# HGRN2 intra-chunk levels batched into three runs with in-place scaled operands, sample-state update merged into one step, and the interleave tables redrawn

A Trainium2 kernel in Tile, reviewed for correctness before it was run.

## The reference

~~~python
import math
import jax, jax.numpy as jnp
from jax import lax
import numpy as np
D_MODEL = 1024
BATCH = 1
SEQ = 512
DEPTH = 1
DEC_BATCH = 8
DEC_SEQ = 4
PAST_LEN = 4096
PAGE_SIZE = 128
HG_HEADS = 4
HG_DK = 128
HG_DV = 128
HG_CHUNK = 64
MLA_HEADS = 4
QK_NOPE = 128
QK_ROPE = 64
V_DIM = 128
Q_LORA = 768
KV_LORA = 256
ROPE_THETA = 10000.0
Q_BLOCK = 128
D_FF = 2816
EPS = 1e-6
HG_KW = HG_HEADS * HG_DK
HG_WIDTH = HG_HEADS * HG_DV
MLA_WIDTH = MLA_HEADS * V_DIM
MIX_WIDTH = HG_WIDTH + MLA_WIDTH
IN_SIZES = (HG_KW, HG_KW, HG_WIDTH, HG_WIDTH, Q_LORA, KV_LORA, QK_ROPE)
IN_WIDTH = sum(IN_SIZES)
IN_OFFSETS = [int(v) for v in np.cumsum(IN_SIZES)[:-1]]
N_NORMS = 6
kernel_name = "hymba_hgrn2_mla_macaron_step"
def rmsnorm(x, g):
    xf = x.astype(jnp.float32)
    y = xf * lax.rsqrt(jnp.mean(xf * xf, axis=-1, keepdims=True) + EPS)
    return (y * g.astype(jnp.float32)).astype(x.dtype)
def rope(x, pos):
    half = x.shape[-1] // 2
    inv = ROPE_THETA ** (-jnp.arange(half, dtype=jnp.float32) / half)
    ang = pos.astype(jnp.float32)[:, None] * inv[None, :]
    cos = jnp.cos(ang)[:, None, :]
    sin = jnp.sin(ang)[:, None, :]
    xf = x.astype(jnp.float32)
    x1, x2 = xf[..., :half], xf[..., half:]
    out = jnp.concatenate([x1 * cos - x2 * sin, x1 * sin + x2 * cos], axis=-1)
    return out.astype(x.dtype)
def swiglu(x, wg, wu, wd):
    return (jax.nn.silu(x @ wg) * (x @ wu)) @ wd
def hgrn2_chunked(q, k, v, logf, s0):
    B, L, H, DK = q.shape
    DV = v.shape[-1]
    C = math.gcd(L, HG_CHUNK)
    n = L // C
    def chunks(a):
        return a.astype(jnp.float32).reshape(B, n, C, H, a.shape[-1]).transpose(1, 0, 3, 2, 4)
    tril = jnp.tril(jnp.ones((C, C), dtype=bool))
    def step(S, inp):
        qc, kc, vc, gc = inp
        b = jnp.cumsum(gc, axis=-2)
        diff = b[..., :, None, :] - b[..., None, :, :]
        decay = jnp.exp(jnp.where(tril[:, :, None], diff, -jnp.inf))
        A = jnp.einsum('bhtsk,bhsk->bhts', decay * qc[..., :, None, :], kc)
        o = jnp.einsum('bhts,bhsv->bhtv', A, vc) + jnp.einsum('bhtk,bhkv->bhtv', qc * jnp.exp(b), S)
        bl = b[..., -1:, :]
        S_new = jnp.exp(bl[..., 0, :])[..., None] * S + jnp.einsum('bhsk,bhsv->bhkv', kc * jnp.exp(bl - b), vc)
        return S_new, o
    S_fin, o = lax.scan(step, s0.astype(jnp.float32), (chunks(q), chunks(k), chunks(v), chunks(logf)))
    o = o.transpose(1, 0, 3, 2, 4).reshape(B, L, H, DV)
    return o.astype(v.dtype), S_fin.astype(s0.dtype)
def mla_attend(q_lat, q_rope, c_kv, k_rope, q_pos, k_pos):
    B, T = q_lat.shape[:2]
    blk = math.gcd(T, Q_BLOCK)
    nb = T // blk
    scale = 1.0 / math.sqrt(QK_NOPE + QK_ROPE)
    def blocks(a):
        return jnp.moveaxis(a.reshape(B, nb, blk, *a.shape[2:]), 1, 0)
    def one(args):
        ql, qr, qp = args
        s = (jnp.einsum('bqhr,bsr->bhqs', ql, c_kv) + jnp.einsum('bqhd,bsd->bhqs', qr, k_rope)).astype(jnp.float32) * scale
        s = jnp.where(k_pos[None, None, None, :] <= qp[None, None, :, None], s, -jnp.inf)
        p = jax.nn.softmax(s, axis=-1).astype(c_kv.dtype)
        return jnp.einsum('bhqs,bsr->bqhr', p, c_kv)
    out = lax.map(one, (blocks(q_lat), blocks(q_rope), q_pos.reshape(nb, blk)))
    return jnp.moveaxis(out, 0, 1).reshape(q_lat.shape)
def mixer(u, pos, past_ckv, past_kr, past_pos, s0, lb, w_in, q_norm_g, w_q_up, kv_norm_g, w_kv_up, hg_norm_g, w_out):
    B, T, _ = u.shape
    z = u @ w_in
    hq, hf, hi, hg, cq, ckv, kr = jnp.split(z, IN_OFFSETS, axis=-1)
    f = lb + (1.0 - lb) * jax.nn.sigmoid(hf.astype(jnp.float32))
    logf = jnp.log(f)
    k = 1.0 - f
    q = jax.nn.silu(hq)
    heads = lambda a, d: a.reshape(B, T, HG_HEADS, d)
    o_h, s_fin = hgrn2_chunked(heads(q, HG_DK), heads(k, HG_DK), heads(hi, HG_DV), heads(logf, HG_DK), s0)
    o_h = rmsnorm(o_h, hg_norm_g) * jax.nn.silu(heads(hg, HG_DV))
    cq = rmsnorm(cq, q_norm_g)
    qh = jnp.einsum('btc,chd->bthd', cq, w_q_up)
    q_nope = qh[..., :QK_NOPE]
    q_r = rope(qh[..., QK_NOPE:], pos)
    c_kv = rmsnorm(ckv, kv_norm_g)
    k_r = rope(kr[:, :, None, :], pos)[:, :, 0, :]
    w_uk = w_kv_up[..., :QK_NOPE]
    w_uv = w_kv_up[..., QK_NOPE:]
    q_lat = jnp.einsum('bthd,rhd->bthr', q_nope, w_uk)
    keys_c = jnp.concatenate([past_ckv, c_kv], axis=1)
    keys_r = jnp.concatenate([past_kr, k_r], axis=1)
    k_pos = jnp.concatenate([past_pos, pos])
    o_lat = mla_attend(q_lat, q_r, keys_c, keys_r, pos, k_pos)
    o_m = jnp.einsum('bthr,rhv->bthv', o_lat, w_uv)
    o = jnp.concatenate([o_h.reshape(B, T, HG_WIDTH), o_m.reshape(B, T, MLA_WIDTH)], axis=-1)
    return o @ w_out, c_kv, k_r, s_fin
def layer(h, pos, past_ckv, past_kr, past_pos, s0, lb, norm_g, wg, wu, wd,
          w_in, q_norm_g, w_q_up, kv_norm_g, w_kv_up, hg_norm_g, w_out):
    h = h + 0.5 * rmsnorm(swiglu(rmsnorm(h, norm_g[0]), wg[0], wu[0], wd[0]), norm_g[1])
    m, c_kv, k_r, s_fin = mixer(rmsnorm(h, norm_g[2]), pos, past_ckv, past_kr, past_pos, s0, lb,
                                w_in, q_norm_g, w_q_up, kv_norm_g, w_kv_up, hg_norm_g, w_out)
    h = h + rmsnorm(m, norm_g[3])
    h = h + 0.5 * rmsnorm(swiglu(rmsnorm(h, norm_g[4]), wg[1], wu[1], wd[1]), norm_g[5])
    return h, c_kv, k_r, s_fin
def setup_inputs(seed: int = 0) -> dict:
    key = jax.random.key(seed)
    ks = jax.random.split(key, 20)
    n_pages = PAST_LEN // PAGE_SIZE
    n_used = DEC_BATCH * n_pages
    n_pool = (5 * n_used) // 4
    nrm = lambda k, shape, s: jax.random.normal(k, shape, dtype=jnp.float32) * s
    page_table = jax.random.permutation(ks[5], n_pool)[:n_used].reshape(DEC_BATCH, n_pages).astype(jnp.int32)
    return {
        "x_prompt": nrm(ks[0], (BATCH, SEQ, D_MODEL), 1.0),
        "x_sample": nrm(ks[1], (DEC_BATCH, DEC_SEQ, D_MODEL), 1.0),
        "cache_kv_latent": nrm(ks[2], (DEPTH, n_pool, PAGE_SIZE, KV_LORA), 1.0),
        "cache_k_rope": nrm(ks[3], (DEPTH, n_pool, PAGE_SIZE, QK_ROPE), 1.0),
        "state_hgrn": nrm(ks[4], (DEPTH, DEC_BATCH, HG_HEADS, HG_DK, HG_DV), 0.5),
        "page_table": page_table,
        "hgrn_lb_logits": nrm(ks[6], (DEPTH + 1, HG_KW), 0.5),
        "norm_g": 1.0 + nrm(ks[7], (DEPTH, N_NORMS, D_MODEL), 0.1),
        "w_ffn_gate": nrm(ks[8], (DEPTH, 2, D_MODEL, D_FF), D_MODEL ** -0.5),
        "w_ffn_up": nrm(ks[9], (DEPTH, 2, D_MODEL, D_FF), D_MODEL ** -0.5),
        "w_ffn_down": nrm(ks[10], (DEPTH, 2, D_FF, D_MODEL), D_FF ** -0.5),
        "w_in": nrm(ks[11], (DEPTH, D_MODEL, IN_WIDTH), D_MODEL ** -0.5),
        "q_norm_g": 1.0 + nrm(ks[12], (DEPTH, Q_LORA), 0.1),
        "w_q_up": nrm(ks[13], (DEPTH, Q_LORA, MLA_HEADS, QK_NOPE + QK_ROPE), Q_LORA ** -0.5),
        "kv_norm_g": 1.0 + nrm(ks[14], (DEPTH, KV_LORA), 0.1),
        "w_kv_up": nrm(ks[15], (DEPTH, KV_LORA, MLA_HEADS, QK_NOPE + V_DIM), KV_LORA ** -0.5),
        "hg_norm_g": 1.0 + nrm(ks[16], (DEPTH, HG_DV), 0.1),
        "w_out": nrm(ks[17], (DEPTH, MIX_WIDTH, D_MODEL), MIX_WIDTH ** -0.5),
    }
def reference(x_prompt, x_sample, cache_kv_latent, cache_k_rope, state_hgrn, page_table,
              hgrn_lb_logits, norm_g, w_ffn_gate, w_ffn_up, w_ffn_down, w_in, q_norm_g, w_q_up,
              kv_norm_g, w_kv_up, hg_norm_g, w_out):
    Bp, Tp, _ = x_prompt.shape
    Bs, Ts, _ = x_sample.shape
    past_len = page_table.shape[1] * cache_kv_latent.shape[2]
    pos_p = jnp.arange(Tp, dtype=jnp.int32)
    pos_s = past_len + jnp.arange(Ts, dtype=jnp.int32)
    past_pos_s = jnp.arange(past_len, dtype=jnp.int32)
    empty_pos = jnp.zeros((0,), dtype=jnp.int32)
    lb_all = jnp.cumsum(jax.nn.softmax(hgrn_lb_logits.astype(jnp.float32), axis=0), axis=0)
    hp, hs = x_prompt, x_sample
    ckv_p, kr_p, st_p, ckv_s, kr_s, st_s = [], [], [], [], [], []
    for l in range(DEPTH):
        w = (lb_all[l], norm_g[l], w_ffn_gate[l], w_ffn_up[l], w_ffn_down[l], w_in[l], q_norm_g[l],
             w_q_up[l], kv_norm_g[l], w_kv_up[l], hg_norm_g[l], w_out[l])
        hp, c1, r1, s1 = layer(hp, pos_p,
                               jnp.zeros((Bp, 0, KV_LORA), hp.dtype), jnp.zeros((Bp, 0, QK_ROPE), hp.dtype),
                               empty_pos, jnp.zeros((Bp, HG_HEADS, HG_DK, HG_DV), hp.dtype), *w)
        past_c = cache_kv_latent[l][page_table].reshape(Bs, past_len, KV_LORA)
        past_r = cache_k_rope[l][page_table].reshape(Bs, past_len, QK_ROPE)
        hs, c2, r2, s2 = layer(hs, pos_s, past_c, past_r, past_pos_s, state_hgrn[l], *w)
        ckv_p.append(c1); kr_p.append(r1); st_p.append(s1)
        ckv_s.append(c2); kr_s.append(r2); st_s.append(s2)
    return (hp, hs, jnp.stack(ckv_p), jnp.stack(kr_p), jnp.stack(st_p),
            jnp.stack(ckv_s), jnp.stack(kr_s), jnp.stack(st_s))
_drawn_inputs = setup_inputs
def setup_inputs(seed=0):
    import zlib
    import numpy as np
    out = dict(_drawn_inputs(seed))
    spreads = {}
    factors = {'cache_k_rope': 3.51, 'q_norm_g': 3.498}
    for name, (base, spread) in spreads.items():
        noise = np.random.default_rng([zlib.crc32(name.encode()), seed]).standard_normal(out[name].shape)
        drawn = base * np.exp(spread * noise) if base else spread * noise
        out[name] = __import__('jax').numpy.asarray(drawn.astype(out[name].dtype))
    for name, factor in factors.items():
        out[name] = (out[name] * factor).astype(out[name].dtype)
    return out
~~~

## The kernel before

This version passed the check below.

Parts that the change does not touch are left out, as marked.

~~~python
import numpy as np
from contextlib import nullcontext, ExitStack, contextmanager
import concourse.bass as bass
import concourse.tile as tile
from concourse import mybir
from concourse._compat import with_exitstack
F32 = mybir.dt.float32
F32R = mybir.dt.float32r
BF16 = mybir.dt.bfloat16
I32 = mybir.dt.int32
U8 = mybir.dt.uint8
AF = mybir.ActivationFunctionType
ALU = mybir.AluOpType
AX = mybir.AxisListType
P = 128
D = 1024
KD = D // P
TP = 512
NB = 8
NT = 4
TS = NB * NT
T = TP + TS
HS = (256, T - 256)
HM = max(HS)
W2 = T // 2
WARM = 2
PACE = 0.75
DFF = 2816
NF = DFF // P
FCH = (((0, 6), (6, 6), (12, 6), (18, 4)), ((0, 6), (6, 6), (12, 5), (17, 5)))
NH = 4
R = 256
RD = 64
QL = 768
KQ = QL // P
PAST = 4096
PAGE = 128
NPG = PAST // PAGE
ROWS = 8
NBLK = PAST * NB // (P * ROWS)
EPS = 1e-6
SCALE = 1.0 / float(np.sqrt(192.0))
NEG = -1e30
STAG = 5
PJ = (0, 0, 0, 0, 4, 4, 2, 1)
DP = 6
LAG, BEG = 2, 0
PJ0, LOOK = 4, 1
W1 = (5, 7)
NPS, PRT = {"ps": 2, "po": 1, "pm": 1, "acc": 4}, "ps"
CYC = ("ps", "po", "ps", "pm")
W0 = 0
JOBS = (0, 1, 2, 6, 7, 8, 3, 4, 5)
CQ, NST = (0, 0, 0, 3, 1), 3
FILL = (13, (7, 8, 9), (1, 2, 3, 4), 4)
PTB, PEB, QNB = 2, 3, 1
LEP, LXP, EB, XB = (), (), 2, 2
PAT = (2, 2, 2, 2, 2, 2, 2, 3, 4, 2, 2, 3, 2)
PATL = (2, 1, 2, 1, 2, 1, 2, 2, 3, 1, 1, 2, 1)
NW, WX = 2, 2
NDEC = 100
JS = ((8, 9), (0, 1), (2, 3), (4, 5), (6, 7))
KHB = 3
LEVELS = (32, 16, 8, 4, 2, 1)
CH = 64
C_ID, C_COS, C_SIN, C_RST, C_CAUS, C_NEW, C_VB, C_P8, C_S4, C_SL = np.cumsum([0, 128, T, T, T, 128, TS, 2, 1, 32]).tolist()
C_SH = C_SL + 16
C_W = C_SH + 2 * TS
V_QG, V_KVG, V_HGG, V_LB = 48, 54, 56, 57
V_N = 65
def _constants():
    cf = np.zeros((P, C_W), np.float32)
    p = np.arange(P)
    cf[:, C_ID : C_ID + P] = np.eye(P, dtype=np.float32)
    pos = np.concatenate([np.arange(TP), PAST + np.tile(np.arange(NT), NB)]).astype(np.float32)
    half = RD // 2
    inv = np.power(np.float32(10000.0), -np.arange(half, dtype=np.float32) / np.float32(half)).astype(np.float32)
    ang = pos[None, :] * inv[p % half][:, None]
    cf[:, C_COS : C_COS + T] = np.cos(ang)
    cf[:, C_SIN : C_SIN + T] = np.sin(ang) * np.where(p % RD < half, -1.0, 1.0)[:, None]
    t = np.arange(T)
    cf[:, C_RST : C_RST + T] = np.where(t < TP, t % CH != 0, t % NT != 0)[None, :]
    cf[:, C_CAUS : C_CAUS + P] = np.where(p[None, :] <= p[:, None], 0.0, NEG)
    qb, qt = p // (NT * NH), (p // NH) % NT
    s = np.arange(TS)
    ok = (s[None, :] // NT == qb[:, None]) & (s[None, :] % NT <= qt[:, None])
    cf[:, C_NEW : C_NEW + TS] = np.where(ok, 0.0, NEG)
    cf[:, C_VB : C_VB + 2] = p[:, None] % TS // NT == 2 * (p[:, None] // TS) + np.arange(2)[None, :]
    for r in range(2):
        cf[:, C_SH + r * TS : C_SH + (r + 1) * TS] = (p[:, None] % TS == s[None, :]) & (s[None, :] // NT == 4 * r + p[:, None] // TS)
    cf[:, C_P8] = p % 16
    cf[:, C_S4 : C_S4 + 32] = p[:, None] % 32 == np.arange(32)[None, :]
    cf[:, C_SL : C_SL + 16] = p[:, None] % 16 == np.arange(16)[None, :]
    cm = np.zeros((P, len(LEVELS) + 1, CH), np.float32)
    pc, tc_ = p % CH, np.arange(CH)
    for i, m in enumerate(LEVELS):
        cm[:, i] = (pc[:, None] // (2 * m) == tc_[None, :] // (2 * m)) & (pc[:, None] // m % 2 == 0) & (tc_[None, :] // m % 2 == 1)
    cm[:, len(LEVELS)] = pc[:, None] == tc_[None, :]
    return cf, cm
@with_exitstack
# ... lines 101 to 105 left out
):
    nc = tc.nc
    sb = ctx.enter_context(tc.tile_pool(name="sb", bufs=1))
    act = ctx.enter_context(tc.tile_pool(name="act", bufs=1))
    pp = ctx.enter_context(tc.tile_pool(name="pp", bufs=1, space=bass.MemoryType.PSUM))
    dr = ctx.enter_context(tc.tile_pool(name="dr", bufs=1, space=bass.MemoryType.DRAM))
    cur = [sb]
    nc.scalar.preload_act_table_set("natural_log_exp_and_others")
    halves = (slice(0, HS[0]), slice(HS[0], T))
    even = (slice(0, W2), slice(W2, T))
    BOTH = (0, 1)
    def mk(shape, dt, tag, bufs=1, pool=None):
        return (pool or cur[-1]).tile(shape, dt, name=tag, tag=tag, bufs=bufs)
    @contextmanager
    def scope(name):
        with tc.tile_pool(name=name, bufs=1, reuse_waits="tile") as p_:
            cur.append(p_)
            yield p_
            cur.pop()
    turns = [0]
    def ps(name, tag="ps", own=False):
# ... lines 127 to 129 left out
        return pp.tile([P, 512], F32, name=name, tag=tag, bufs=NPS[tag])
    def f32(ap):
        return ap.bitcast(F32)
    def actslot(name, x, dt=F32, shape=None, n=None):
        return mk(shape or [P, KD, n or HS[x]], dt, name + "ab"[x], pool=act)
    ident = mk([P, P], F32, "ident")
    h = [None, None]
    def hslices(lo, n, parts=halves):
        out = []
        for x in BOTH:
            o = parts[x].start
            a, b = max(lo, o), min(lo + n, parts[x].stop)
            if a < b:
                out.append((x, slice(a - o, b - o), slice(a - lo, b - lo)))
        return out
    def gcol(j):
        return gv[:, j : j + 1]
    def split(hi, lo, src, eng=None):
        nc.scalar.copy(hi, src)
        (eng or nc.vector).tensor_tensor(lo, src, f32(hi), op=ALU.subtract)
    def tmp(tag, n, bufs=2, pool=sb):
        return mk([P, HM], F32, tag, bufs, pool=pool)[:, :n]
    def sumsq(srcs, eng=None):
        n = srcs[0].shape[-1]
        acc = tmp("ssq", n)
        for k, s in enumerate(srcs):
            if k == 0:
                nc.scalar.activation(acc, s, AF.Square)
            else:
                q = tmp("sq1", n)
                nc.scalar.activation(q, s, AF.Square)
                (eng or nc.vector).tensor_tensor(acc, acc, q, op=ALU.add)
        return allsum(acc)
    def allsum(acc):
# ... lines 164 to 167 left out
    def rstd(out, ss, n, r=None):
        t = tmp("rs_t", out.shape[-1])
        if r is None:
            nc.scalar.activation(t, ss, AF.Ln, scale=1.0 / n, bias=epst)
            return nc.scalar.activation(out, t, AF.Exp, scale=-0.5)
        else:
            nc.vector.tensor_tensor(t, r, r, op=ALU.mult)
            nc.vector.scalar_tensor_tensor(t, ss, 1.0 / n, t, op0=ALU.mult, op1=ALU.mult)
            nc.scalar.activation(t, t, AF.Ln, scale=1.0, bias=epst)
            nc.scalar.activation(t, t, AF.Exp, scale=-0.5)
            nc.vector.tensor_tensor(out, t, r, op=ALU.mult)
    def scaled_split(hi, lo, src, g):
        nc.scalar.mul(hi, src, g)
        nc.vector.scalar_tensor_tensor(lo, src, g, f32(hi), op0=ALU.mult, op1=ALU.subtract)
    def parted_u(norm, x):
        n = h[x].shape[-1]
        u = actslot("uh", x, F32R, n=n), actslot("ul", x, F32R, n=n), tmp("rn" + "ab"[x], n, 1)
        def part(ks):
            for k in ks:
                scaled_split(u[0][:, k], u[1][:, k], h[x][:, k], gcol(norm * 8 + k))
        return u, part
# ... lines 189 to 197 left out
    def weight(srcs, kt, staged=False, home=None):
# ... lines 199 to 209 left out
        else:
            wh, wl = home
        n = P // len(srcs)
        for i, s in enumerate(srcs):
            nc.sync.dma_start(w[:, :kt, i * n : (i + 1) * n], s)
        with tc.issue_after(behind[1].ins) if behind[1] is not None else nullcontext():
            nc.scalar.copy(wh[:, :kt], w[:, :kt])
        nc.vector.tensor_tensor(wl[:, :kt], w[:, :kt], f32(wh[:, :kt]), op=ALU.subtract)
        return wh, wl, kt
    def mm3(out, pairs):
        n = 0
        last = 3 * len(pairs) - 1
        for (ah, al), (bh, bl) in pairs:
            for a, b in ((ah, bh), (ah, bl), (al, bh)):
# ... lines 224 to 231 left out
    def gemm_q(wt, act_, step=2):
# ... lines 233 to 235 left out
        for k in range(kt):
            if k and k % step == 0:
                yield
            for i, (a, b) in enumerate(((wh, act_[0]), (wh, act_[1]), (wl, act_[0]))):
                nc.tensor.matmul(acc[:, :n], a[:, k], b[:, k], start=k + i == 0, stop=k == kt - 1 and i == 2)
        return acc[:, :n]
    def gemm_2(wts, act_):
        kt = wts[0][2]
        n = act_[0].shape[-1]
        accs = [ps("acc", "acc")[:, :n] for _ in wts]
        for ks in (range(kt - 1), (kt - 1,)):
            for (wh, wl, _), acc in zip(wts, accs):
                for k in ks:
                    for i, (a, b) in enumerate(((wh, act_[0]), (wh, act_[1]), (wl, act_[0]))):
                        nc.tensor.matmul(acc, a[:, k], b[:, k], start=k + i == 0, stop=k == kt - 1 and i == 2)
# ... lines 251 to 369 left out
    sp = sst.enter_context(tc.tile_pool(name="str", bufs=1, side="right", reuse_waits="tile"))
    UB = [[actslot(n, x, F32R, n=W2) for n in ("uh", "ul")] for x in BOTH]
# ... lines 372 to 376 left out
    def raw_pair(src, f):
        return [raw(src, f + i) for i in range(2)]
    def parts(pair, ks):
        return [t[:, ks] for t in pair]
    lo4, hi4 = slice(0, 4), slice(4, 8)
# ... lines 382 to 394 left out
    def ucol(x, k):
        return [t[:, k % 4] for t in ((B11, B21), (U4, B22))[x][k // 4]]
    def classic(ws, C, x, col=ucol, r=None):
        for i in range(2):
            acc = ps("acc", "acc")[:, :W2]
# ... lines 400 to 485 left out
    U = [None, None]
    hsp = dr.tile([P, KD, T], F32, name="hsp", tag="hsp")
# ... lines 488 to 491 left out
    with scope("ffn0") as pool:
# ... lines 493 to 522 left out
        def seven(w, C, mid=None):
            w1, w2 = w
            S = mk([P, 2, 4, P], F32, "S", 2)
# ... lines 526 to 539 left out
            X, Y, Z = ps("X", "acc")[:, :W2], ps("Y", "acc")[:, :W2], ps("Z")[:, :W2]
# ... lines 541 to 585 left out
        for j in range(NF // 2):
            if j:
                late = G, V
            G, V = (c[:, j % 2] for c in Cq)
# ... lines 590 to 600 left out
            if j:
                H = [mk([P, 2, 2, W2], F32R, n, 3) for n in ("hh", "hl")]
# ... lines 603 to 616 left out
        H = [mk([P, 2, 2, W2], F32R, n, 3) for n in ("hh", "hl")]
        for i in range(2):
            gated(H, G, V, i)
        hs.append(H)
        f0, nf = NF - 6, 6
        if True:
            if True:
                sst.close()
                st = stg.enter_context(tc.tile_pool(name="st", bufs=1, side="right", reuse_waits="tile"))
                h = [actslot("h", x, n=W2) for x in BOTH]
                sacc = {x: tmp("ssm" + "ab"[x], W2, 1, pool) for x in BOTH}
            for grp in ((0, 1), (2,), tuple(range(KD - STAG, KD))):
# ... lines 629 to 632 left out
                accs = {}
                def lastdown(x, d, ks):
                    if (x, d) not in accs:
                        accs[x, d] = ps("acc", "acc")[:, :W2]
                    for k in ks:
                        for n, (p, q) in enumerate(((0, 0), (0, 1), (1, 0))):
                            nc.tensor.matmul(accs[x, d], wts[d][p][:, k], hs[k // 2][q][:, k % 2, x], start=k + n == 0, stop=k == nf - 1 and n == 2)
                late = grp[0] == 0
# ... lines 641 to 644 left out
                for x in BOTH:
                    for d in grp:
                        lastdown(x, d, range(4 if late else 0, nf))
                        acc = accs[x, d]
                        nc.vector.tensor_tensor(mT[x][:, d], mT[x][:, d], acc, op=ALU.add)
                        scale_sq(sacc[x], mT[x], d, gq, 1)
                    if staged:
                        ends.append(post(x, mT[x], sacc[x], None, to_mix))
                        next(ends[-1])
        wcnt[0] += 1
        first_w = []
        for n, i in enumerate(JOBS[:NST]):
            first_w.append(weight([wcols(w_in, 0, KD, 2048 + i * P)], KD, True))
            if n == 0:
                nc.sync.dma_start(h[1], x_t[1])
# ... lines 660 to 662 left out
        for x in BOTH:
            nc.sync.dma_start(hsp[:, :, even[x]], h[x])
    oT = [actslot("m", x) for x in BOTH]
    u4 = {}
    def fetch(x, slot, src):
        h[x] = mk([P, KD, HS[x]], F32, slot, pool=dK if slot == "q0" else act)
        nc.sync.dma_start(h[x], src)
    dK = ctx.enter_context(tc.tile_pool(name="dk", bufs=1))
# ... lines 671 to 674 left out
    def project(x, nxt=None):
# ... lines 676 to 678 left out
        for k in range(KD):
            split(oh[:, k], ol[:, k], oT[x][:, k])
        yield
        mT = actslot("m", x)
# ... lines 683 to 689 left out
    with scope("mix") as mx_:
# ... lines 691 to 699 left out
        def cq(j, a, x):
# ... lines 701 to 703 left out
            if j:
                nc.vector.tensor_tensor(s_q[x], s_q[x], q, op=ALU.add)
        def kvz(j, a, x):
            nc.scalar.copy(zkv[:, j, even[x]], a)
# ... lines 708 to 715 left out
        def some(n):
            for i in [i for _, i in zip(range(n), jobs)]:
                srcs, ev, j = job(i)
                w = weight(srcs, KD)
# ... lines 720 to 730 left out
        for k in range(KD):
            for z, (w, _, _) in zip(zx, first):
                for n, (a, b) in enumerate(((0, 0), (0, 1), (1, 0))):
                    nc.tensor.matmul(z, w[a][:, k], U[1][b][:, k], start=k + n == 0, stop=k == KD - 1 and n == 2)
        for z, (w, ev, j) in zip(zx, first):
            ev(j, z, 1)
        for x in BOTH:
            rstd_u(U[x], x)
        stg.close()
        def rope(dst, src):
# ... lines 741 to 745 left out
            nc.vector.tensor_tensor(dst, src, cosT, op=ALU.mult)
            nc.vector.tensor_tensor(dst, dst, sw, op=ALU.add)
        def hgrn(hd):
            def zcol(z, off):
                w = weight([wcols(w_in, 0, KD, off + hd * P)], KD)
                for x, hs in enumerate(even):
                    a = yield from gemm_q(w, U[x])
                    nc.vector.tensor_tensor(z[:, hs], a, U[x][2], op=ALU.mult)
                    if x == 0:
                        yield
            H = {}
            def four(out, t):
                for g in range(0, P, TS):
                    nc.tensor.matmul(out[g : g + TS, :P], t[:, TP:], ident, start=True, stop=True, skip_group_check=True)
            def pre():
                q = mk([P, T], F32, "g_q", 2)
# ... lines 762 to 770 left out
                sigmoid(f, k)
                nc.vector.tensor_scalar(out=f, in0=f, scalar1=lb1[:, hd : hd + 1], scalar2=lb[:, hd : hd + 1], op0=ALU.mult, op1=ALU.add)
                nc.vector.tensor_scalar(out=k, in0=f, scalar1=-1.0, scalar2=1.0, op0=ALU.mult, op1=ALU.add)
                nc.scalar.activation(f, f, AF.Ln)
                nc.vector.tensor_tensor_scan(b, rst, f, 0.0, op0=ALU.mult, op1=ALU.add)
                yield
                v = mk([P, T], F32, "g_f", 2)
                yield from zcol(v, 1024)
                vn = mk([P, 4, P], F32, "g_vn", 2)
                tp = ps("tp")
                for c in range(4):
                    nc.tensor.transpose(tp[:, c * P : (c + 1) * P], v[:, c * P : (c + 1) * P], ident)
                nc.scalar.copy(vn, tp.rearrange("p (c d) -> p c d", c=4))
                tp = ps("tp")
                four(tp, v)
                vs = mk([P, P], F32, "g_vs", 2)
                nc.scalar.copy(vs, tp[:, :P])
                yield
                gt = gx[:, 2 * (hd % 2) + 1]
                yield from zcol(gt, 1536)
                sg = mk([P, T], F32, "g_sg")
                sigmoid(sg, gt)
                nc.vector.tensor_tensor(gt, gt, sg, op=ALU.mult)
                H.update(q=q, k=k, b=b, vn=vn, vs=vs, gt=gt)
                yield
            def chunks():
                for c in range(4):
                    for e in range(2):
                        yield c, e, slice(e * CH, (e + 1) * CH), slice((2 * c + e) * CH, (2 * c + e + 1) * CH)
            def levels():
                q, k, b = H["q"], H["k"], H["b"]
                A = mk([P, 4, CH], F32, "g_A")
                As = mk([TS, TS], F32, "g_As")
                nc.gpsimd.memset(A, 0.0)
                nc.gpsimd.memset(As, 0.0)
                for l, m in enumerate(LEVELS + (0,)):
                    if m:
                        n = (T if m <= 2 else TP) // (2 * m)
                        E = mk([P, T], F32, "g_E", EB)
                        X = mk([P, T], F32, "g_X", XB)
                        def v4(t):
                            return t[:, : n * 2 * m].rearrange("p (n t m) -> p n t m", t=2, m=m)
                        c_ = v4(b)[:, :, 0, m - 1 : m].broadcast_to([P, n, m])
                        eng = nc.gpsimd if m in LEP else nc.vector
                        eng.tensor_tensor(v4(E)[:, :, 0], c_, v4(b)[:, :, 0], op=ALU.subtract)
                        eng.tensor_tensor(v4(E)[:, :, 1], v4(b)[:, :, 1], c_, op=ALU.subtract)
                        nc.scalar.activation(E[:, : n * 2 * m], E[:, : n * 2 * m], AF.Exp)
                        eng = nc.gpsimd if m in LXP else nc.vector
                        eng.tensor_tensor(v4(X)[:, :, 0], v4(k)[:, :, 0], v4(E)[:, :, 0], op=ALU.mult)
                        eng.tensor_tensor(v4(X)[:, :, 1], v4(q)[:, :, 1], v4(E)[:, :, 1], op=ALU.mult)
                        kx, qx = X, X
                    else:
                        kx, qx = k, q
                    pa = ps("pa")
                    if m:
                        w = CH // (2 * m)
                        def up(t):
                            return t.rearrange("p (n t m) -> p n t m", t=2, m=m)[:, :, 1]
                        for c, e, es, cs in chunks():
                            nc.tensor.matmul(pa[es, c * 32 : (c + 1) * 32].rearrange("p (n m) -> p n m", m=m), kx[:, cs], up(qx[:, cs]), start=True, stop=True, skip_group_check=True)
                        Av = A.rearrange("p c (n t m) -> p c n t m", t=2, m=m)[:, :, :, 1]
                        mv = up(msk[:, l])[:, None].broadcast_to([P, 4, w, m])
                        pv = pa[:, :P].rearrange("p (c n m) -> p c n m", c=4, m=m)
                        nc.vector.copy_predicated(Av, mv, pv)
                    else:
                        for c, e, es, cs in chunks():
                            nc.tensor.matmul(pa[es, c * CH : (c + 1) * CH], kx[:, cs], qx[:, cs], start=True, stop=True, skip_group_check=True)
                        nc.vector.copy_predicated(A, msk[:, l : l + 1, :].broadcast_to([P, 4, CH]), pa[:, : 4 * CH].rearrange("p (c t) -> p c t", c=4))
                    if m <= 2:
                        pa = ps("pa")
                        nc.tensor.matmul(pa[:TS, :TS], kx[:, TP:], qx[:, TP:], start=True, stop=True)
                        nc.vector.copy_predicated(As, msk[:TS, l, :TS], pa[:TS, :TS])
                    yield
                H.update(A=A, As=As)
            def rows(o, out, n, m):
                ss = mk([P, 4], F32, "g_ss", 2)[:m, :n]
                sq = mk([P, P], F32, "g_sq", 2)
                for c in range(n):
                    nc.scalar.activation(sq[:m], o[:m, c * P : (c + 1) * P], AF.Square, accum_out=ss[:, c : c + 1])
                nc.scalar.activation(ss, ss, AF.Ln, scale=1.0 / P, bias=epst[:m])
                nc.scalar.activation(ss, ss, AF.Exp, scale=-0.5)
                nc.vector.tensor_tensor(out, o[:m, : n * P].rearrange("p (c v) -> p c v", c=n), ss[:, :, None].broadcast_to([m, n, P]), op=ALU.mult)
            def tail():
                q, k, b, vn, vs, gt, A, As = (H[n] for n in ("q", "k", "b", "vn", "vs", "gt", "A", "As"))
                eb = mk([P, T], F32, "g_eb")
                nc.scalar.activation(eb, b, AF.Exp)
                nc.vector.tensor_tensor(q, q, eb, op=ALU.mult)
                kd = mk([P, T], F32, "g_E", EB)
                for lo, n, m in ((0, TP // CH, CH), (TP, NB, NT)):
                    bv = b[:, lo : lo + n * m].rearrange("p (n m) -> p n m", m=m)
                    nc.vector.tensor_tensor(kd[:, lo : lo + n * m].rearrange("p (n m) -> p n m", m=m), bv[:, :, m - 1 : m].broadcast_to([P, n, m]), bv, op=ALU.subtract)
                nc.scalar.activation(kd, kd, AF.Exp)
                nc.vector.tensor_tensor(k, k, kd, op=ALU.mult)
                kn = mk([P, 4, P], F32, "g_kn")
                tp = ps("tp")
                for c in range(4):
                    nc.tensor.transpose(tp[:, c * P : (c + 1) * P], k[:, c * P : (c + 1) * P], ident)
                nc.scalar.copy(kn, tp.rearrange("p (c d) -> p c d", c=4))
                tp = ps("tp")
                four(tp, k)
                ks = mk([P, P], F32, "g_ks")
                nc.scalar.copy(ks, tp[:, :P])
                yield
                S0 = mk([P, NB, P], F32, "g_S0")
                nc.sync.dma_start(S0, state[:, hd].rearrange("b k v -> k b v"))
                pS = [ps("pS") for _ in range(2)]
                for c, e, es, cs in chunks():
                    nc.tensor.matmul(pS[e][:, c * P : (c + 1) * P], kn[es, c], vn[es, c], start=True, stop=True, skip_group_check=True)
                Sc = mk([P, 8, P], F32, "g_S")
                nc.vector.tensor_copy(Sc[:, 0], pS[0][:, :P])
                for c, e, es, cs in chunks():
                    i = 2 * c + e
                    if i:
                        nc.vector.scalar_tensor_tensor(Sc[:, i], Sc[:, i - 1], eb[:, cs.stop - 1 : cs.stop], pS[e][:, c * P : (c + 1) * P], op0=ALU.mult, op1=ALU.add)
                o = ps("o")
                for c, e, es, cs in chunks():
                    nc.tensor.matmul(o[es, c * P : (c + 1) * P], A[es, c], vn[es, c], start=c == 0, stop=c == 0, skip_group_check=True)
                nc.sync.dma_start(st_p[hd], Sc[:, 7])
                yield
                for c, e, es, cs in chunks():
                    if c + e:
                        nc.tensor.matmul(o[es, c * P : (c + 1) * P], q[:, cs], Sc[:, 2 * c + e - 1], start=False, stop=True, skip_group_check=True)
                ob = mk([P, 4, P], F32, "g_o")
                rows(o, ob, 4, P)
                oq = ps("oq")
                for r in range(2):
                    for c in range(4):
                        nc.tensor.matmul(oq[c * TS : (c + 1) * TS, r * P : (r + 1) * P], q[:, TP:], S0[:, 4 * r + c], start=True, stop=True, skip_group_check=True)
                oqs = mk([P, 2, P], F32, "g_oq")
                nc.scalar.copy(oqs, oq[:, : 2 * P].rearrange("p (r v) -> p r v", r=2))
                nc.vector.tensor_tensor(S0, S0, eb[:, TP:].rearrange("p (b t) -> p b t", t=NT)[:, :, NT - 1 : NT].broadcast_to([P, NB, P]), op=ALU.mult)
                vb = mk([P, 2, P], F32, "g_vb")
                nc.vector.tensor_tensor(vb, vs[:, None, :].broadcast_to([P, 2, P]), vblk[:, :, None].broadcast_to([P, 2, P]), op=ALU.mult)
                yield
                o = ps("o")
                nc.tensor.matmul(o[:TS, :P], As, vs[:TS], start=True, stop=False, skip_group_check=True)
                for r in range(2):
                    nc.tensor.matmul(o[:TS, :P], sel_s[:, r], oqs[:, r], start=False, stop=r == 1, skip_group_check=True)
                osb = mk([TS, 1, P], F32, "g_os")
                rows(o, osb, 1, TS)
                yield
                tp = ps("tp")
                for c in range(4):
                    nc.tensor.transpose(tp[:, c * P : (c + 1) * P], ob[:, c], ident)
                for x, ts, hs in ((0, slice(0, 2 * P), slice(0, 2 * P)), (1, slice(2 * P, TP), slice(0, 2 * P))):
                    nc.vector.scalar_tensor_tensor(oT[x][:, hd, hs], tp[:, ts], hgc, gt[:, ts], op0=ALU.mult, op1=ALU.mult)
                for r in range(2):
                    pS = [ps("pS") for _ in range(2)]
                    for g in (2 * r, 2 * r + 1):
                        gs = slice(g * TS, (g + 1) * TS)
                        nc.tensor.matmul(pS[g % 2][:, : 2 * P], ks[gs], vb[gs].rearrange("p b d -> p (b d)"), start=True, stop=True)
                    for g in (2 * r, 2 * r + 1):
                        nc.vector.tensor_tensor(S0[:, 2 * g : 2 * g + 2], S0[:, 2 * g : 2 * g + 2], pS[g % 2][:, : 2 * P].rearrange("p (b d) -> p b d", b=2), op=ALU.add)
                    if r == 0:
                        tp = ps("tp")
                        nc.tensor.transpose(tp[:, :TS], osb[:, 0], ident[:TS, :TS])
                        nc.vector.scalar_tensor_tensor(oT[1][:, hd, 2 * P :], tp[:, :TS], hgc, gt[:, TP:], op0=ALU.mult, op1=ALU.mult)
                    yield
                nc.sync.dma_start(st_s[:, hd].rearrange("b k v -> k b v"), S0)
            return pre, levels, tail
        with scope("hg"):
            rst = mk([P, T], F32, "rst")
            nc.scalar.dma_start(rst, cf[:, C_RST : C_RST + T])
            vblk = mk([P, 2], F32, "vblk")
            nc.scalar.dma_start(vblk, cf[:, C_VB : C_VB + 2])
            sel_s = mk([P, 2, TS], F32, "sel_s")
            nc.scalar.dma_start(sel_s, cf[:, C_SH : C_SH + 2 * TS].rearrange("p (r t) -> p r t", r=2))
            hgc = gcol(V_HGG)
            gx = mk([P, 4, T], F32, "ha", pool=act)
            hs_ = [hgrn(hd) for hd in range(NH)]
            for _ in hs_[0][0]():
                pass
            for hd in range(NH):
                nx = hs_[hd + 1][0]() if hd + 1 < NH else some(CQ[hd])
                step = 0
                for ph in hs_[hd][1:]:
                    for _ in ph():
                        for _ in range((PAT if hd + 1 < NH else PATL)[step]):
                            next(nx, None)
                        step += 1
                for _ in nx:
                    pass
        with scope("at2"):
            Vh = mk([P, 4, NH * P], F32R, "Vh")
            Vl = mk([P, 4, NH * P], F32R, "Vl")
            ukT = mk([P, NH, R], F32, "ukT")
            qr2 = mk([P, NH, T], F32R, "qr2")
            Q = [(qh[x], ql[x]) for x in BOTH]
            with scope("kv"):
                wkv = mk([P, 2, 1024], F32, "wkv")
                nc.sync.dma_start(wkv, w_kv.rearrange("(k p) f -> p k f", p=P))
                more(CQ[4])
                s_kv = mk([P, T], F32, "s_kv")
                krT = mk([P, T], F32, "krT")
                for x, hs in enumerate(even):
                    nc.vector.tensor_tensor(krz[:, hs], krz[:, hs], U[x][2], op=ALU.mult)
                for x, hs in enumerate(even):
                    rstd(s_kv[:, hs], sumsq([zc[:, j, hs] for j in range(2)]), R, U[x][2])
                rope(krT, krz)
# ... lines 970 to 983 left out
                for j in range(2):
                    split(uv[:, 0, j].rearrange("p (h c) -> p h c", h=NH), uv[:, 1, j].rearrange("p (h c) -> p h c", h=NH), wk4[:, j, :, P:])
                Knh, Knl = (actslot(n, 1, F32R, [P, NH, TP]) for n in ("uh", "ul"))
                def keys(hd):
                    a = ps("acc", "acc")
                    mm3(a, [((uk[:, 0, j, hd], uk[:, 1, j, hd]), (Kh[:, j, :TP], Kl[:, j, :TP])) for j in range(2)])
                    split(Knh[:, hd], Knl[:, hd], a)
                def values(i):
                    a = ps("acc", "acc")
                    ts = slice(i * P, (i + 1) * P)
                    mm3(a, [((Kh[:, j, ts], Kl[:, j, ts]), (uv[:, 0, j], uv[:, 1, j])) for j in range(2)])
                    split(Vh[:, i], Vl[:, i], a)
                for x in BOTH:
                    rstd(s_q[x], allsum(s_q[x]), QL, U[x][2])
                for g in range(2):
                    w = weight([w_qr[2 * g + i] for i in range(2)], KQ)
                    a = [gemm(w, Q[x]) for x in BOTH]
                    qz = mk([P, T], F32, "qz")
                    for x, hs in enumerate(even):
                        nc.vector.tensor_tensor(qz[:, hs], a[x], s_q[x], op=ALU.mult)
                    qr = mk([P, T], F32, "qr")
                    rope(qr, qz)
                    for i in range(2):
                        a_, b_ = slice(i * RD, (i + 1) * RD), slice((1 - i) * RD, (2 - i) * RD)
                        nc.scalar.copy(qr2[a_, 2 * g + i], qr[a_])
                        nc.vector.tensor_tensor(qr2[b_, 2 * g + i], qr[a_], f32(qr2[a_, 2 * g + i]), op=ALU.subtract)
                    for i in range(2):
                        nc.scalar.copy(qsT[0:RD, 2, :, :, 2 * g + i], qr[i * RD : (i + 1) * RD, TP:].rearrange("p (b t) -> p b t", b=NB))
                    keys(2 * g)
                    keys(2 * g + 1)
                for i in range(4):
                    values(i)
                po = ps("po")
                for j in range(2):
                    nc.tensor.transpose(po[:TS, j * P : (j + 1) * P], ckT[:, j, TP:], ident)
                nc.vector.tensor_copy(cns, po[:TS, :R])
                nc.sync.dma_start(ckv_p, ckT[:, :, :TP])
                nc.sync.dma_start(kr_p, krT[0:RD, :TP])
                nc.sync.dma_start(ckv_s, cns)
                nc.sync.dma_start(kr_s, krT[0:RD, TP:])
                for j in range(2):
                    nc.vector.tensor_copy(kss[:, j], ckT[:, j, TP:])
                nc.vector.tensor_copy(kss[0:RD, 2], krT[0:RD, TP:])
            att = ExitStack()
            att.enter_context(scope("at3"))
# ... lines 1029 to 1047 left out
            def soft(hd, x):
# ... lines 1049 to 1053 left out
                for qt in (q0, q0 + 1):
                    qs = slice(qt * P, (qt + 1) * P)
                    ls = slice((qt - q0) * P, (qt - q0 + 1) * P)
                    N = (qt + 1) * P
                    s = ss[qt] = ps("s")
# ... lines 1059 to 1061 left out
                    for a_, b_ in ((qnh[:, ls], kn[0]), (qnh[:, ls], kn[1]), (qnl[:, ls], kn[0]), (qr, kr[0]), (qr, kr[1])):
                        nc.tensor.matmul(s[:, :N], a_, b_, start=n == 0, stop=False, skip_group_check=True)
                        n += 1
                    nc.tensor.matmul(s[:, qt * P : N], idb, causb, start=False, stop=True, skip_group_check=True)
                for qt in (q0, q0 + 1):
                    N = (qt + 1) * P
# ... lines 1068 to 1072 left out
                    sm = mk([P, 1], F32, "sm", 2, pool=sb)
                    nc.scalar.activation(pe[:, :N], s[:, :N], AF.Exp, scale=SCALE, bias=mx, accum_out=sm)
                    nc.vector.reciprocal(sm, sm)
                    nc.vector.tensor_scalar_mul(pe[:, :N], pe[:, :N], sm)
                return pes
            def value(hd, x, pes):
# ... lines 1079 to 1081 left out
                for qt in (q0, q0 + 1):
                    tp = ps("tp")
                    for k in range(qt + 1):
                        nc.tensor.transpose(tp[:, k * P : (k + 1) * P], pes[qt][:, k * P : (k + 1) * P], ident)
                    ds = slice((qt - q0) * P, (qt - q0 + 1) * P)
                    split(PTh[:, : qt + 1, ds], PTl[:, : qt + 1, ds], tp.rearrange("p (k t) -> p k t", k=4)[:, : qt + 1])
                o = ps("o")
                n = 0
                hs = slice(hd * P, (hd + 1) * P)
                for k in range(q0 + 2):
                    lo = P if k == q0 + 1 else 0
                    for a_, b_ in ((Vh, PTh), (Vh, PTl), (Vl, PTh)):
                        nc.tensor.matmul(o[:, lo : 2 * P], a_[:, k, hs], b_[:, k, lo:], start=n == 0, stop=n == 3 * q0 + 5, skip_group_check=True)
                        n += 1
                nc.scalar.copy(oT[x][:, NH + hd, : 2 * P], o[:, : 2 * P])
            def decode_prep():
                for j in range(10):
# ... lines 1099 to 1104 left out
            def qsplit(b):
                q = qbd[b % 2]
                bs = slice(b * 16, b * 16 + 16)
                for g in range(4):
                    gs = slice(g * 32, g * 32 + 32)
                    (nc.scalar.copy if g % 2 else nc.vector.tensor_copy)(q[gs, :, g % 2 * 16 : g % 2 * 16 + 16], qrep[gs, :, bs])
            def to_ffn(x):
                u4[x], part = parted_u(4, x)
# ... lines 1113 to 1143 left out
            hs2 = dr.tile([P, KD, HS[0]], F32, name="hs2", tag="hs2")
            osp = dr.tile([P, KD, HS[1]], F32, name="osp", tag="osp")
# ... lines 1146 to 1155 left out
    with scope("dec"):
# ... lines 1157 to 1276 left out
        def decode():
            H = [Half(n) for n in range(NH2)]
# ... lines 1279 to 1453 left out
_OUTS = [
# ... lines 1455 to 1495 left out
def kernel(**inputs):
# ... lines 1497 to 1501 left out
    args = [nc.dram_tensor(n, a.shape, mybir.dt.from_np(a.dtype), kind="ExternalInput").ap() for n, a in arrays.items()]
    for i, shape in enumerate(_OUTS):
        args.append(nc.dram_tensor(f"out_{i}", shape, F32, kind="ExternalOutput").ap())
# ... lines 1505 to 1509 left out
~~~

## The change

The seven decay levels of the HGRN2 chunk product are handled in three runs. Each run packs the score matrices of its levels side by side in one PSUM bank, and the next run's scaled operands are prepared before the current run's matmuls. The exponentials are multiplied by k and q in place, so the separate X tiles go away and their space becomes two more E slots. The decode-state update does its four group products in one step using two full banks instead of four half banks, and `PAT`/`PATL` are re-cut for the smaller number of steps.

~~~diff
--- before.py
+++ after.py
@@ -53,11 +53,11 @@
 JOBS = (0, 1, 2, 6, 7, 8, 3, 4, 5)
 CQ, NST = (0, 0, 0, 3, 1), 3
 FILL = (13, (7, 8, 9), (1, 2, 3, 4), 4)
 PTB, PEB, QNB = 2, 3, 1
-LEP, LXP, EB, XB = (), (), 2, 2
-PAT = (2, 2, 2, 2, 2, 2, 2, 3, 4, 2, 2, 3, 2)
-PATL = (2, 1, 2, 1, 2, 1, 2, 2, 3, 1, 1, 2, 1)
+EB, RUNL = 4, ((32, 16), (8, 4), (2, 1, 0))
+PAT = (5, 5, 4, 3, 4, 2, 2, 5)
+PATL = (4, 4, 3, 2, 3, 1, 1, 3)
 NW, WX = 2, 2
 NDEC = 100
 JS = ((8, 9), (0, 1), (2, 3), (4, 5), (6, 7))
 KHB = 3
@@ -802,45 +802,54 @@
                 A = mk([P, 4, CH], F32, "g_A")
                 As = mk([TS, TS], F32, "g_As")
                 nc.gpsimd.memset(A, 0.0)
                 nc.gpsimd.memset(As, 0.0)
-                for l, m in enumerate(LEVELS + (0,)):
-                    if m:
-                        n = (T if m <= 2 else TP) // (2 * m)
-                        E = mk([P, T], F32, "g_E", EB)
-                        X = mk([P, T], F32, "g_X", XB)
-                        def v4(t):
-                            return t[:, : n * 2 * m].rearrange("p (n t m) -> p n t m", t=2, m=m)
-                        c_ = v4(b)[:, :, 0, m - 1 : m].broadcast_to([P, n, m])
-                        eng = nc.gpsimd if m in LEP else nc.vector
-                        eng.tensor_tensor(v4(E)[:, :, 0], c_, v4(b)[:, :, 0], op=ALU.subtract)
-                        eng.tensor_tensor(v4(E)[:, :, 1], v4(b)[:, :, 1], c_, op=ALU.subtract)
-                        nc.scalar.activation(E[:, : n * 2 * m], E[:, : n * 2 * m], AF.Exp)
-                        eng = nc.gpsimd if m in LXP else nc.vector
-                        eng.tensor_tensor(v4(X)[:, :, 0], v4(k)[:, :, 0], v4(E)[:, :, 0], op=ALU.mult)
-                        eng.tensor_tensor(v4(X)[:, :, 1], v4(q)[:, :, 1], v4(E)[:, :, 1], op=ALU.mult)
-                        kx, qx = X, X
-                    else:
-                        kx, qx = k, q
+                def scaled(m):
+                    n = (T if m <= 2 else TP) // (2 * m)
+                    E = mk([P, T], F32, "g_E", EB)
+                    def v4(t):
+                        return t[:, : n * 2 * m].rearrange("p (n t m) -> p n t m", t=2, m=m)
+                    c_ = v4(b)[:, :, 0, m - 1 : m].broadcast_to([P, n, m])
+                    nc.vector.tensor_tensor(v4(E)[:, :, 0], c_, v4(b)[:, :, 0], op=ALU.subtract)
+                    nc.vector.tensor_tensor(v4(E)[:, :, 1], v4(b)[:, :, 1], c_, op=ALU.subtract)
+                    nc.scalar.activation(E[:, : n * 2 * m], E[:, : n * 2 * m], AF.Exp)
+                    nc.vector.tensor_tensor(v4(E)[:, :, 0], v4(k)[:, :, 0], v4(E)[:, :, 0], op=ALU.mult)
+                    nc.vector.tensor_tensor(v4(E)[:, :, 1], v4(q)[:, :, 1], v4(E)[:, :, 1], op=ALU.mult)
+                    return E, E
+                def up(t, m):
+                    return t.rearrange("p (n t m) -> p n t m", t=2, m=m)[:, :, 1]
+                ops = [scaled(m) for m in RUNL[0]]
+                for i, ms in enumerate(RUNL):
+                    cur = ops
+                    if i + 1 < len(RUNL):
+                        ops = [scaled(m) if m else (k, q) for m in RUNL[i + 1]]
                     pa = ps("pa")
-                    if m:
-                        w = CH // (2 * m)
-                        def up(t):
-                            return t.rearrange("p (n t m) -> p n t m", t=2, m=m)[:, :, 1]
+                    col = 0
+                    outs = []
+                    for m, (kx, qx) in zip(ms, cur):
+                        w = 32 if m else CH
+                        po = pa[:, col : col + 4 * w].rearrange("p (c t) -> p c t", c=4)
+                        col += 4 * w
+                        outs.append(po)
                         for c, e, es, cs in chunks():
-                            nc.tensor.matmul(pa[es, c * 32 : (c + 1) * 32].rearrange("p (n m) -> p n m", m=m), kx[:, cs], up(qx[:, cs]), start=True, stop=True, skip_group_check=True)
-                        Av = A.rearrange("p c (n t m) -> p c n t m", t=2, m=m)[:, :, :, 1]
-                        mv = up(msk[:, l])[:, None].broadcast_to([P, 4, w, m])
-                        pv = pa[:, :P].rearrange("p (c n m) -> p c n m", c=4, m=m)
-                        nc.vector.copy_predicated(Av, mv, pv)
-                    else:
-                        for c, e, es, cs in chunks():
-                            nc.tensor.matmul(pa[es, c * CH : (c + 1) * CH], kx[:, cs], qx[:, cs], start=True, stop=True, skip_group_check=True)
-                        nc.vector.copy_predicated(A, msk[:, l : l + 1, :].broadcast_to([P, 4, CH]), pa[:, : 4 * CH].rearrange("p (c t) -> p c t", c=4))
-                    if m <= 2:
-                        pa = ps("pa")
-                        nc.tensor.matmul(pa[:TS, :TS], kx[:, TP:], qx[:, TP:], start=True, stop=True)
-                        nc.vector.copy_predicated(As, msk[:TS, l, :TS], pa[:TS, :TS])
+                            if m:
+                                nc.tensor.matmul(po[es, c].rearrange("p (n m) -> p n m", m=m), kx[:, cs], up(qx[:, cs], m), start=True, stop=True, skip_group_check=True)
+                            else:
+                                nc.tensor.matmul(po[es, c], kx[:, cs], qx[:, cs], start=True, stop=True, skip_group_check=True)
+                    if min(ms) <= 2:
+                        pb = ps("pa")
+                        for j, (kx, qx) in enumerate(cur):
+                            nc.tensor.matmul(pb[:TS, j * TS : (j + 1) * TS], kx[:, TP:], qx[:, TP:], start=True, stop=True, skip_group_check=True)
+                    for j, (m, po) in enumerate(zip(ms, outs)):
+                        l = (LEVELS + (0,)).index(m)
+                        if m:
+                            Av = A.rearrange("p c (n t m) -> p c n t m", t=2, m=m)[:, :, :, 1]
+                            mv = up(msk[:, l], m)[:, None].broadcast_to([P, 4, CH // (2 * m), m])
+                            nc.vector.copy_predicated(Av, mv, po.rearrange("p c (n m) -> p c n m", m=m))
+                        else:
+                            nc.vector.copy_predicated(A, msk[:, l : l + 1, :].broadcast_to([P, 4, CH]), po)
+                        if m <= 2:
+                            nc.vector.copy_predicated(As, msk[:TS, l, :TS], pb[:TS, j * TS : (j + 1) * TS])
                     yield
                 H.update(A=A, As=As)
             def rows(o, out, n, m):
                 ss = mk([P, 4], F32, "g_ss", 2)[:m, :n]
@@ -913,20 +922,19 @@
                 for c in range(4):
                     nc.tensor.transpose(tp[:, c * P : (c + 1) * P], ob[:, c], ident)
                 for x, ts, hs in ((0, slice(0, 2 * P), slice(0, 2 * P)), (1, slice(2 * P, TP), slice(0, 2 * P))):
                     nc.vector.scalar_tensor_tensor(oT[x][:, hd, hs], tp[:, ts], hgc, gt[:, ts], op0=ALU.mult, op1=ALU.mult)
-                for r in range(2):
-                    pS = [ps("pS") for _ in range(2)]
-                    for g in (2 * r, 2 * r + 1):
-                        gs = slice(g * TS, (g + 1) * TS)
-                        nc.tensor.matmul(pS[g % 2][:, : 2 * P], ks[gs], vb[gs].rearrange("p b d -> p (b d)"), start=True, stop=True)
-                    for g in (2 * r, 2 * r + 1):
-                        nc.vector.tensor_tensor(S0[:, 2 * g : 2 * g + 2], S0[:, 2 * g : 2 * g + 2], pS[g % 2][:, : 2 * P].rearrange("p (b d) -> p b d", b=2), op=ALU.add)
-                    if r == 0:
-                        tp = ps("tp")
-                        nc.tensor.transpose(tp[:, :TS], osb[:, 0], ident[:TS, :TS])
-                        nc.vector.scalar_tensor_tensor(oT[1][:, hd, 2 * P :], tp[:, :TS], hgc, gt[:, TP:], op0=ALU.mult, op1=ALU.mult)
-                    yield
+                pS = [ps("pS") for _ in range(2)]
+                for g in range(4):
+                    gs = slice(g * TS, (g + 1) * TS)
+                    nc.tensor.matmul(pS[g % 2][:, g // 2 * 2 * P : (g // 2 + 1) * 2 * P], ks[gs], vb[gs].rearrange("p b d -> p (b d)"), start=True, stop=True, skip_group_check=True)
+                tp = ps("tp")
+                nc.tensor.transpose(tp[:, :TS], osb[:, 0], ident[:TS, :TS])
+                nc.vector.scalar_tensor_tensor(oT[1][:, hd, 2 * P :], tp[:, :TS], hgc, gt[:, TP:], op0=ALU.mult, op1=ALU.mult)
+                for g in range(2):
+                    Sg = S0.rearrange("p (r g b) d -> p g r (b d)", r=2, g=2)[:, g]
+                    nc.vector.tensor_tensor(Sg, Sg, pS[g].rearrange("p (r q) -> p r q", r=2), op=ALU.add)
+                yield
                 nc.sync.dma_start(st_s[:, hd].rearrange("b k v -> k b v"), S0)
             return pre, levels, tail
         with scope("hg"):
             rst = mk([P, T], F32, "rst")
~~~

## The check

The check is the build for the chip, then a run in the instruction-level simulator with its race detector on. The run must end, and the outputs must be finite and agree with the reference within bounds. The ways it can end:

A. it passes
B. a data race: two accesses to the same memory (SBUF, PSUM or DRAM) that nothing orders, a PSUM bank conflict among them
C. a semaphore race: a wait that different increments can meet, or an increment or clear that is not ordered with a wait and can change what the wait sees
D. deadlock or hang: instructions wait on each other for ever, whether the build finds the cycle, the simulator stops, or the run times out
E. NaN or inf turns up in an output or on the way
F. wrong values: finite, but they differ from the reference by more than the check allows
G. a read of memory that was never written or still holds another tile's data, or an access out of bounds
H. the build refuses the kernel: no space, an operand or instruction that the hardware rules do not allow, or a check of the builder such as low-precision accumulation
I. the chip stops the program with an error

## The review, before the run

**Least trusted: the merged `pS` update in `tail`.** `ks[gs]` and `vb[gs]` start at partition 32g with K=32, so the four matmuls occupy four different row groups of the PE array. Each writes all 128 output partitions.

The new destination is `pS[g % 2][:, g // 2 * 2 * P : (g // 2 + 1) * 2 * P]`:
- g=0 goes to bank 0, columns 0–255.
- g=1 goes to bank 1, columns 0–255.
- g=2 goes to bank 0, columns 256–511.
- g=3 goes to bank 1, columns 256–511.

So row tiles 0 and 2 share one bank in all four quadrants, and row tiles 1 and 3 share the other. The columns are disjoint, so there is no data dependence. What remains is issue order on PE, and matmuls in different row groups overlap. The g=1 matmul between them uses another row group and separates nothing.

The Trainium skill's "PSUM — Partial Sum Buffer" page says two TensorE writes from different row tiles of one tiling mode into one bank × quadrant collide, even at different columns, and that software must keep them apart. These matmuls write 256 fp32 columns each, well above the four columns at which that page reports the error.

The old code never did this. Each `pS` tile took one group, and the r=1 pair used fresh tiles. Elsewhere the same care shows: `pS[e][:, c * P ...]` keeps row tile e in its own bank, and `o[es]` from `A[es, c]` uses disjoint quadrants. `skip_group_check=True` only silences the accumulation-group check and orders nothing. The way out would be Tile adding a PE-to-PE wait for a same-bank pair, or a simulator that treats PE as fully serial.

**State layout.** `"p (r g b) d -> p g r (b d)"` gives batch 4r+2g+b. Group 2r+g sits in `pS[g]`, half r. This matches, and all 512 columns are written before the read.

**E slots.** Tiles are taken in the order 32, 16, 8, 4, 2, 1, kd over `EB = 4`. Levels 2 and 1 reuse the slots of 32 and 16, whose matmuls were issued in the previous run. `kd`, and then the next head, wait only on earlier work. Space equals the old 2+2 tiles.

**In-place multiply.** Input and output of each half have the same access pattern, and Tile orders the Exp before it. Exponents stay ≤ 0, as before.

**Unwritten columns.** For m > 2 only 512 columns of E are written. `kx[:, TP:]` is read only when `min(ms) <= 2`, which is the run (2, 1, 0), where n·2m = 544 or the operands are k and q.

**PSUM columns.** The runs use 128+128, 128+128 and 128+128+256 = 512 columns, so one bank suffices. `pb` uses 96. These `pa` matmuls contract over all 128 rows and differ only in column tile, so they do not have the row-tile hazard. Each is a lone start/stop product, so clearing the bits loses nothing.

**Masks.** `(LEVELS + (0,)).index(m)` returns the old l, and the A and As views keep their shapes. The predicated copies have disjoint masks.

**k and q.** The m=0 operands are read before `tail` overwrites them, and Tile tracks that hazard.

**PSUM slots.** At most `pS`, `pS`, `tp` are live together at the end of `tail`, against four slots in `CYC`. `pa`/`pb` are consumed in one step. The long-lived `o` sees the same interleaved work as before.

**Steps.** 3 + 5 = 8 yields, and both tables have eight entries. Sums remain 30 and 21. The totals at the end of `levels` remain 14 and 11. Leftover work is drained by `for _ in nx`.

**Names.** `cur` in `levels` is local; `mk` keeps its own closure over the pool list. The removed `LEP`, `LXP` and `XB` have no remaining visible use.

Chances: A 0.37, B 0.50, C 0.01, D 0.03, E 0.01, F 0.03, G 0.01, H 0.02, I 0.02.

Forecast: B

## The result

The version failed with a data race.

~~~text
PsumBankConflict: PSUM bank conflict (core 0): PE WRITE(pS_5739) and the earlier PE WRITE(pS_5739) both use PSUM bank 2, partitions 0-31, and nothing orders them: the earlier instruction is PE instruction #3583 and engine PE is only synchronized with PE instructions through #3563. PSUM collision: two Tensor Engine matmuls from different row tiles (stationary operands at SBUF partitions 0 and 64, tiling mode 32x128) write the same PSUM bank quadrant (partitions 0-127 and 0-127) without ordering. The PE array runs different row tiles of one tiling mode concurrently; on trn2 this is NRT error 1004 (PSUM_COLLISION) at 4 or more fp32 columns per matmul and silently wrong sums at 1-2 columns. Order the two with a semaphore wait, or put them on different banks. (neuron-cc's scheduler fences such pairs, in a pass concourse does not run; Tile serializes the accesses to each PSUM bank.)
Prior Instruction I-5741 :  PE Matmult wait:S[DVE_49]>=703 out=[dt.float32@pS_5739_set:[[512, 128], [1, 256]]] in=[dt.float32@g_vb_5673_set:[[256, 32], [1, 256]], dt.float32@g_ks_5551_set:[[128, 32], [1, 128]]] start_tensor_calc=True stop_tensor_calc=True tile_size=(32, 128) tile_position=(0, 0) 
Current Instruction I-5743 :  PE Matmult out=[dt.float32@pS_5739_set+256:[[512, 128], [1, 256]]] in=[dt.float32@g_vb_5673_set+16384:[[256, 32], [1, 256]], dt.float32@g_ks_5551_set+8192:[[128, 32], [1, 128]]] start_tensor_calc=True stop_tensor_calc=True tile_size=(32, 128) tile_position=(64, 0)  update:S[PE_49]+=2
~~~

## The repair

A later version passed the same check. Against the failing version:

~~~diff
--- before.py
+++ after.py
@@ -917,28 +917,27 @@
                     nc.tensor.matmul(o[:TS, :P], sel_s[:, r], oqs[:, r], start=False, stop=r == 1, skip_group_check=True)
                 osb = mk([TS, 1, P], F32, "g_os")
                 rows(o, osb, 1, TS)
                 yield
                 tp = ps("tp")
                 for c in range(4):
                     nc.tensor.transpose(tp[:, c * P : (c + 1) * P], ob[:, c], ident)
                 for x, ts, hs in ((0, slice(0, 2 * P), slice(0, 2 * P)), (1, slice(2 * P, TP), slice(0, 2 * P))):
                     nc.vector.scalar_tensor_tensor(oT[x][:, hd, hs], tp[:, ts], hgc, gt[:, ts], op0=ALU.mult, op1=ALU.mult)
-                pS = [ps("pS") for _ in range(2)]
-                for g in range(4):
-                    gs = slice(g * TS, (g + 1) * TS)
-                    nc.tensor.matmul(pS[g % 2][:, g // 2 * 2 * P : (g // 2 + 1) * 2 * P], ks[gs], vb[gs].rearrange("p b d -> p (b d)"), start=True, stop=True, skip_group_check=True)
                 tp = ps("tp")
                 nc.tensor.transpose(tp[:, :TS], osb[:, 0], ident[:TS, :TS])
                 nc.vector.scalar_tensor_tensor(oT[1][:, hd, 2 * P :], tp[:, :TS], hgc, gt[:, TP:], op0=ALU.mult, op1=ALU.mult)
-                for g in range(2):
-                    Sg = S0.rearrange("p (r g b) d -> p g r (b d)", r=2, g=2)[:, g]
-                    nc.vector.tensor_tensor(Sg, Sg, pS[g].rearrange("p (r q) -> p r q", r=2), op=ALU.add)
+                pS = [ps("pS") for _ in range(4)]
+                for g in range(4):
+                    gs = slice(g * TS, (g + 1) * TS)
+                    nc.tensor.matmul(pS[g][:, : 2 * P], ks[gs], vb[gs].rearrange("p b d -> p (b d)"), start=True, stop=True)
+                for g in range(4):
+                    nc.vector.tensor_tensor(S0[:, 2 * g : 2 * g + 2], S0[:, 2 * g : 2 * g + 2], pS[g][:, : 2 * P].rearrange("p (b d) -> p b d", b=2), op=ALU.add)
                 yield
                 nc.sync.dma_start(st_s[:, hd].rearrange("b k v -> k b v"), S0)
             return pre, levels, tail
         with scope("hg"):
             rst = mk([P, T], F32, "rst")
             nc.scalar.dma_start(rst, cf[:, C_RST : C_RST + T])
             vblk = mk([P, 2], F32, "vblk")
             nc.scalar.dma_start(vblk, cf[:, C_VB : C_VB + 2])
             sel_s = mk([P, 2, TS], F32, "sel_s")
~~~

## Which parts matter

Each of these was run through the same check:

- only the part of the repair at lines 926 to 929 (from `pS = [ps("pS") for _ in range(2)]`) of the failing version: gave wrong values ("output 0 (1, 512, 1024): relative error 7.543e-06 (under 2e-2 is asked for); farthest at (0, 125, 230): 2.556227684020996 for 2.5563347339630127 / output 1 (8, 4, 1024): relative error 7.444e-05 (under 2e-2 is asked for); farthest at (4, 1, 204): -0.6446844339370728 for -0.6455996036529541 / output 2 (1, 1, 512, 256): relative error 2.996e-06 (under 2e-2 is asked for); farthest at (0, 0, 291, 242): 0.6253582239151001 for 0.6253830194473267")
- only the part of the repair at lines 933 to 935 (from `for g in range(2):`) of the failing version: failed with a data race, as before

## Why

The fault lies in the merged sample-state update at the end of `tail`: `pS = [ps("pS") for _ in range(2)]` and the loop that writes `pS[g % 2][:, g // 2 * 2 * P : (g // 2 + 1) * 2 * P]`.

With `gs = slice(g * TS, (g + 1) * TS)` and `TS` = 32, the four matmuls take their operands at partitions 0, 32, 64 and 96. Each contracts 32 rows and writes all 128 output partitions, so the four run in four different row tiles of the PE array. Two tiles serve four groups:
- g=0 and g=2 share `pS[0]`, columns 0–255 and 256–511.
- g=1 and g=3 share `pS[1]` in the same way.

A [128, 512] fp32 tile is one bank, so row tiles 0 and 64 write every quadrant of one bank.

The message fits this pair exactly. The prior instruction has `tile_position=(0, 0)` and writes `pS_5739_set` from its start. The current one has `tile_position=(64, 0)` and writes `pS_5739_set+256`. Its operands start at `g_vb_5673_set+16384` (64 rows of 256) and `g_ks_5551_set+8192` (64 rows of 128), so it is the g=2 trip.

The printed current instruction carries no wait. The earlier write is PE instruction #3583, while PE is synchronized with its own instructions only through #3563. Program order on PE does not order different row tiles of one tiling mode, and disjoint columns do not help because the conflict goes by bank and quadrant. The pair g=1, g=3 has the same form. The printed report names only the first pair.

The version before gave each group its own tile: two per `r`, with fresh ones for the second `r`.

The repair deletes lines 926 to 929, allocates `pS = [ps("pS") for _ in range(4)]`, and writes `pS[g][:, : 2 * P]`. No tile of this update takes two row tiles any more. This cures the fault, since there is no shared bank left to order. That four consecutive calls get four different banks rests on `CYC` and `NPS`, which hold 2 + 1 + 1 slots. The body of `ps` is left out above, but the later version passed.

The part runs agree:
- With only lines 926 to 929 removed, the run got as far as comparing outputs and reported no race. The adds then read the earlier `pS` of `tail`, so the group products are lost. The printed errors of outputs 0 to 2 are all under the bound. That the failing output is `st_s` is an inference from the code.
- With only lines 933 to 935 replaced, the shared-bank matmuls remain and the race returns.

Both parts are therefore needed. The first removes the conflict and the second computes the update again.

The repair also places the `osb` transpose before the four `pS` tiles. In the other order, `tp` would need a slot held by a `pS` tile whose adds come later in the code. No run separates that move. The return to four separate adds follows from four tiles.

The three-run levels, the four E slots, the in-place products and the step tables are unchanged in the later version that passed, so they do not cause the fault by themselves.

The evidence does not settle why Tile put no wait between the two writes, although the message says it serializes the accesses to each PSUM bank. Nor does it show whether `skip_group_check=True` plays any part. The repair drops that flag, but no run changes it alone.

## On a chip

It should be expected to do harm on a chip too. The Trainium skill's "PSUM — Partial Sum Buffer" page records two TensorE writes from different row tiles of one tiling mode into one bank and quadrant as raising error 1004 at four or more fp32 columns, and these write 256 each. No chip run of this kernel is shown.

## The review in hindsight

The review named the cause and chose the right letter. The deciding step was listing bank, columns and row tile for each g, then noting that "The g=1 matmul between them uses another row group and separates nothing." The message reports exactly the g=0 and g=2 pair.

Its contrast with the version before, one group per `pS` tile, is the form the repair restores. Its clearing of the `pa` matmuls, the E slots, the masks and the step counts also held: those lines are unchanged in the version that passed.

The way out that the review stated was a PE-to-PE wait from Tile or a simulator that treats PE as serial. The printed message shows that neither applied here.

## What to carry to other kernels

When matmuls with fewer than 128 contraction rows are packed into fewer PSUM tiles, list for each one the start partition of its operands, its bank and its output quadrants. Two different row tiles of one tiling mode must not write the same bank and quadrant unordered, even at disjoint columns, and issue order on TensorE does not order them. Do not count on Tile to insert the wait. One bank per row tile removed the conflict here.
